# A change to a kernel

A Trainium2 kernel in raw Bass. Each change is traced through the code before it is run; then its result is given, and at the end why.

## The inputs

From the reference program:

~~~python
D_MODEL = 1024
BATCH = 1
SEQ = 512
DEPTH = 2
DEC_BATCH = 1
DEC_SEQ = 512
PAST_LEN = 128
N_META = 16
GRID_W = 64
Q_BLOCK = 128
RMS_EPS = 1e-6
ROPE_THETA = 10000.0
MLA_HEADS = 4
MLA_Q_RANK = 384
MLA_KV_RANK = 256
MLA_NOPE = 128
MLA_ROPE = 64
MLA_V = 128
MLA_QK = MLA_NOPE + MLA_ROPE
CONV_DIM = D_MODEL // 2
CONV_WIDTH = 3
IN0_SPLITS = (MLA_Q_RANK, MLA_KV_RANK, MLA_ROPE, CONV_DIM, CONV_DIM, CONV_DIM)
IN0_DIM = MLA_Q_RANK + MLA_KV_RANK + MLA_ROPE + 3 * CONV_DIM
MIX0_DIM = MLA_HEADS * MLA_V + CONV_DIM
GQA_Q_HEADS = 8
GQA_KV_HEADS = 2
GQA_GROUP = GQA_Q_HEADS // GQA_KV_HEADS
GQA_HEAD_DIM = 128
AXIAL_DIM = GQA_HEAD_DIM // 2
IN1_DIM = (GQA_Q_HEADS + 2 * GQA_KV_HEADS) * GQA_HEAD_DIM
MIX1_DIM = GQA_Q_HEADS * GQA_HEAD_DIM
FFN_HIDDEN = ((8 * D_MODEL + 3 * 256 - 1) // (3 * 256)) * 256
N_EVEN = (DEPTH + 1) // 2
N_ODD = DEPTH // 2
kernel_name = 'hybrid_mla_conv_gqa_axial_encoder'
_drawn_inputs = setup_inputs
def setup_inputs(seed: int = 0) -> dict:
    key = jax.random.key(seed)
    ks = jax.random.split(key, 22)
    def dense(k, shape, fan_in):
        return jax.random.normal(k, shape, jnp.float32) * fan_in ** -0.5
    def gain(k, shape):
        return 1.0 + 0.02 * jax.random.normal(k, shape, jnp.float32)
    return {
        'x_prompt': jax.random.normal(ks[0], (BATCH, SEQ, D_MODEL), jnp.float32),
        'x_sample': jax.random.normal(ks[1], (DEC_BATCH, DEC_SEQ, D_MODEL), jnp.float32),
        'meta_tokens': jax.random.normal(ks[2], (N_META, D_MODEL), jnp.float32),
        'mix_norm_g': gain(ks[3], (DEPTH, D_MODEL)),
        'ffn_norm_g': gain(ks[4], (DEPTH, D_MODEL)),
        'mla_w_in': dense(ks[5], (N_EVEN, D_MODEL, IN0_DIM), D_MODEL),
        'mla_q_a_g': gain(ks[6], (N_EVEN, MLA_Q_RANK)),
        'mla_kv_a_g': gain(ks[7], (N_EVEN, MLA_KV_RANK)),
        'mla_w_uq': dense(ks[8], (N_EVEN, MLA_Q_RANK, MLA_HEADS * MLA_QK), MLA_Q_RANK),
        'mla_w_ukv': dense(ks[9], (N_EVEN, MLA_KV_RANK, MLA_HEADS * (MLA_NOPE + MLA_V)), MLA_KV_RANK),
        'mla_q_g': gain(ks[10], (N_EVEN, MLA_QK)),
        'mla_k_g': gain(ks[11], (N_EVEN, MLA_QK)),
        'conv_w': dense(ks[12], (N_EVEN, CONV_WIDTH, CONV_DIM), CONV_WIDTH),
        'even_w_out': dense(ks[13], (N_EVEN, MIX0_DIM, D_MODEL), MIX0_DIM),
        'gqa_w_qkv': dense(ks[14], (N_ODD, D_MODEL, IN1_DIM), D_MODEL),
        'gqa_q_g': gain(ks[15], (N_ODD, GQA_HEAD_DIM)),
        'gqa_k_g': gain(ks[16], (N_ODD, GQA_HEAD_DIM)),
        'odd_w_out': dense(ks[17], (N_ODD, MIX1_DIM, D_MODEL), MIX1_DIM),
        'ffn_w1': dense(ks[18], (DEPTH, D_MODEL, FFN_HIDDEN), D_MODEL),
        'ffn_w3': dense(ks[19], (DEPTH, D_MODEL, FFN_HIDDEN), D_MODEL),
        'ffn_w2': dense(ks[20], (DEPTH, FFN_HIDDEN, D_MODEL), FFN_HIDDEN),
    }
def setup_inputs(seed=0):
    import zlib
    import numpy as np
    out = dict(_drawn_inputs(seed))
    spreads = {}
    factors = {'ffn_norm_g': 3.177,
     'mla_q_a_g': 8.0,
     'mla_kv_a_g': 8.0,
     'mla_q_g': 8.0,
     'mla_k_g': 8.0,
     'gqa_q_g': 24.251,
     'gqa_k_g': 23.796}
    for name, (base, spread) in spreads.items():
        noise = np.random.default_rng([zlib.crc32(name.encode()), seed]).standard_normal(out[name].shape)
        drawn = base * np.exp(spread * noise) if base else spread * noise
        out[name] = jnp.asarray(drawn.astype(out[name].dtype))
    for name, factor in factors.items():
        out[name] = (out[name] * factor).astype(out[name].dtype)
    return out
~~~

## The kernel

This version passes the check below. Parts that the changes do not touch are left out, as marked.

~~~python
from contextlib import ExitStack
import numpy as np
import concourse.bass as bass
from concourse import mybir
F32 = mybir.dt.float32
F32R = mybir.dt.float32r
I32 = mybir.dt.int32
ALU = mybir.AluOpType
ACT = mybir.ActivationFunctionType
AXIS_X = mybir.AxisListType.X
P = 128
SEQS = 2
META = 16
SEQ = 512
LEN = META + SEQ
TOKENS = SEQS * LEN
D = 1024
KC = D // P
MAIN = SEQ // P
TILES = MAIN + 1
NT = SEQS * TILES
EPS = 1e-6
HALF = LEN // 2
Q_RANK, KV_RANK, ROPE, NOPE, VDIM = 384, 256, 64, 128, 128
QK = NOPE + ROPE
HEADS0 = 4
CONV = 512
CONV_CHUNKS = CONV // P
LAT = Q_RANK + KV_RANK + ROPE
HEADS1, KV_HEADS1, HD = 8, 2, 128
HIDDEN = 2816
# ... lines 32 to 37 stand in the diff
    s, j = divmod(tile, TILES)
    return s * LEN + (META + j * P if j < MAIN else 0)
def line_table():
    freq = np.float32(10000.0) ** (-np.arange(0, ROPE, 2, dtype=np.float32) / np.float32(ROPE))
    out = np.zeros((P, TILES, 2, ROPE // 2), np.float32)
    for j in range(TILES):
        pos = (np.arange(P) + (META + j * P if j < MAIN else 0)).astype(np.float32)
# ... lines 45 to 47 left out
def axial_table():
    freq = np.float32(10000.0) ** (-np.arange(0, 64, 2, dtype=np.float32) / np.float32(64))
    out = np.zeros((P, TILES, 2, 2, 32), np.float32)
# ... lines 51 to 57 left out
def program(nc, x_prompt, x_sample, meta_tokens, mix_norm_g, ffn_norm_g, mla_w_in, mla_q_a_g, mla_kv_a_g,
# ... lines 59 to 61 left out
    with ctx:
# ... lines 63 to 65 left out
        def sem(name):
            in_use.append(nc.alloc_semaphore(name=name))
            return in_use[-1]
# ... lines 69 to 76 left out
        w_hi = sb("w_hi", [P, 4 * UNIT], F32R)
        w_lo = sb("w_lo", [P, 4 * UNIT], F32R)
# ... lines 79 to 83 left out
        stage = sb("stage", [P, 3 * UNIT])
        ident = sb("ident", [P, P])
        rope = sb("rope", [P, TILES * 128])
        gain_cols = sb("gain_cols", [P, 4 * KC + 3 * CONV_CHUNKS])
        gain_rows = sb("gain_rows", [P, Q_RANK + KV_RANK + 2 * QK])
        tmp = sb("tmp", [P, UNIT])
        stat = sb("stat", [P, 132])
        mean_col = sb("mean_col", [P, 1])
        PS = ctx.enter_context(nc.psum_tensor("PS", [P, 8, 512], F32))
# ... lines 93 to 100 left out
        V, A, G, T = nc.vector, nc.scalar, nc.gpsimd, nc.tensor
        def product(out, a_hi, a_lo, b_hi, b_lo, first, last):
            T.matmul(out, a_lo, b_hi, start=first, stop=False)
            T.matmul(out, a_hi, b_lo, start=False, stop=False)
            return T.matmul(out, a_hi, b_hi, start=False, stop=last)
# ... lines 106 to 120 left out
        def load_phase():
            const_in, gains_in, x_in = sem("const_in"), sem("gains_in"), [sem(f"x_in{i}") for i in range(9)]
            made, turned, gains_t, h_copied = sem("made"), sem("turned"), sem("gains_t"), sem("h_copied")
            h_copied_act, squared, summed = sem("h_copied_act"), sem("h0_squared"), sem("h0_summed")
# ... lines 125 to 127 left out
            with nc.Block() as block:
                @block.sync
                def _(sp):
                    for i in range(8):
                        src = (x_prompt, x_sample)[i // 4][0]
                        sp.dma_start(x_rows[:, i, :], src[(i % 4) * P:(i % 4 + 1) * P, :]).then_inc(x_in[i], 16)
                @block.scalar
                def _(act):
                    act.dma_start(meta_rows, meta_tokens).then_inc(x_in[8], 16)
                    for n, (src, l) in enumerate(((mix_norm_g, 0), (ffn_norm_g, 0), (mix_norm_g, 1), (ffn_norm_g, 1))):
                        act.dma_start(stage[KC * n:KC * (n + 1), 0:P],
                                      src[l].rearrange("(c p) -> c p", p=P)).then_inc(gains_in, 16)
                    act.dma_start(stage[4 * KC:4 * KC + 12, 0:P],
                                  conv_w[0].rearrange("j (c p) -> (j c) p", p=P)).then_inc(gains_in, 16)
                    act.dma_start(rope[:, 0:TILES * ROPE], line_rope).then_inc(const_in, 16)
                    at = 0
                    for src, n in ((mla_q_a_g, Q_RANK), (mla_kv_a_g, KV_RANK), (mla_q_g, QK), (mla_k_g, QK)):
                        act.dma_start(gain_rows[:, at:at + n], src[0].partition_broadcast(P)).then_inc(const_in, 16)
                        at += n
                    for c in range(KC):
                        act.wait_ge(turned, 2 * c + 3)
                        A.activation(h[:, c, LEN + META:2 * LEN], PS[:, (2 * c + 1) % 6, :], ACT.Copy).then_inc(h_copied_act, 1)
# ... lines 150 to 154 left out
                def _(pool):
                    G.memset(ident[:, :], 0.0).then_inc(made, 1)
                    G.memset(mean_col[:, :], 1.0 / D).then_inc(made, 1)
# ... lines 158 to 207 left out
        class Norm:
# ... lines 209 to 214 left out
            def round_x(self, g):
                t0, n = self.groups[g]
                for c in range(KC):
                    A.activation(x_hi[:, c, t0:t0 + n], h[:, c, t0:t0 + n], ACT.Copy,
                                 scale=self.gain[:, c:c + 1]).then_inc(self.x_rounded, 1)
# ... lines 220 to 241 left out
            def turn_rstd(self, pe):
                pe.wait_ge(self.rstd_ready, 1)
                for i in self.tiles:
                    t0 = token_column(i)
                    n = META if i % TILES == MAIN else P
                    bank, col = divmod(t0, 400)
# ... lines 248 to 250 left out
            def copy_rows(self, dve, link):
# ... lines 252 to 254 left out
                for a, b in cuts:
                    bank = a // 400
# ... lines 257 to 261 left out
        def gates_steps():
# ... lines 263 to 268 left out
            units = 3 * CONV_CHUNKS
# ... lines 270 to 296 left out
            def scalar(act, round_piece):
                for n in range(units + 4):
                    at = slice((n % 3) * UNIT, (n % 3 + 1) * UNIT)
# ... lines 300 to 405 left out
        ckv = hT[:, NT * 512:NT * 832].rearrange("p (i n) -> p i n", i=NT)
        q_tok0 = wide[:, 0:NT * 768].rearrange("p (i n) -> p i n", i=NT)
        v_tok0 = mid[:, 0:NT * 512].rearrange("p (i n) -> p i n", i=NT)
# ... lines 409 to 423 left out
        def latents_phase(gates):
# ... lines 425 to 486 left out
            with nc.Block() as block:
# ... lines 488 to 497 left out
                def _(act):
                    gates.scalar(act, round_piece)
                    for n in range(2 * NT):
# ... lines 501 to 510 left out
                        if e:
                            A.activation(no_use[0][:, Q_RANK:Q_RANK + ROPE], PS[:, n % 4, KV_RANK:KV_RANK + ROPE], ACT.Square,
                                         scale=rstd[:, i:i + 1], accum_out=kr_ssq[:, i:i + 1])
# ... lines 514 to 559 left out
                def _(pe):
# ... lines 561 to 574 left out
                    for n in range(2 * NT + 1):
                        if n < 2 * NT:
# ... lines 577 to 579 left out
                            for k in range(rank[n // NT] // P):
                                at = (n % 2) * Q_RANK + k * P
# ... lines 582 to 668 left out
        v_tok1 = mid[:, NT * 256:NT * 512].rearrange("p (i n) -> p i n", i=NT)
        q_tok1 = wide[:, :].rearrange("p (i n) -> p i n", i=8)
        def qkv_phase():
            loaded = [sem(f"p_loaded{i}") for i in range(3)]
            rounded, split, done, copied, squared, summed, scaled, normed = (
                sem(f"p_{x}") for x in ("rounded", "split", "done", "copied", "squared", "summed", "scaled", "normed"))
            consts = sem("p_consts")
# ... lines 676 to 679 left out
            def rows(i):
                return (i // TILES) * MAIN + i % TILES
            with nc.Block() as block:
                @block.sync
                def _(sp):
                    for n in range(12):
# ... lines 686 to 692 left out
                        if n == 2:
                            sp.dma_start(rope[:, :], axial_rope).then_inc(consts, 16)
                            sp.dma_start(gain_rows[:, 0:HD], gqa_q_g[0].partition_broadcast(P)).then_inc(consts, 16)
                            sp.dma_start(gain_rows[:, HD:2 * HD], gqa_k_g[0].partition_broadcast(P)).then_inc(consts, 16)
                    sp.wait_ge(consts, 48)
                @block.scalar
                def _(act):
                    def round_block(block_):
                        for n in range(4 * block_, 4 * block_ + 4):
# ... lines 702 to 704 left out
                            A.activation(w_hi[:, (n % 4) * UNIT:(n % 4 + 1) * UNIT],
                                         stage[:, (n % 3) * UNIT:(n % 3 + 1) * UNIT], ACT.Copy).then_inc(rounded, 1)
# ... lines 707 to 711 left out
                    for n, (b, i) in enumerate(work):
                        past = 3 * sum(n >= e - 1 for e in ends)
                        act.wait_ge(done, n + 1 + past)
                        if b == 2:
                            A.activation(v_tok1[:, i, :], PS[:, n % 6, 256:512], ACT.Copy, scale=rstd[:, i:i + 1])
                            out = k_tok1[:, i, :]
                            A.activation(out, PS[:, n % 6, 0:256], ACT.Copy, scale=rstd[:, i:i + 1]).then_inc(copied, 1)
                        else:
                            out = q_tok1[:, rows(i), b * 512:(b + 1) * 512]
                            A.activation(out, PS[:, n % 6, :], ACT.Copy, scale=rstd[:, i:i + 1]).then_inc(copied, 1)
# ... lines 722 to 724 left out
                def _(pool):
                    def split_block(block_):
                        for n in range(4 * block_, 4 * block_ + 4):
                            pool.wait_ge(rounded, n + 1)
                            w = slice((n % 4) * UNIT, (n % 4 + 1) * UNIT)
                            G.tensor_tensor(w_lo[:, w], stage[:, (n % 3) * UNIT:(n % 3 + 1) * UNIT],
                                            w_hi[:, w].bitcast(F32), ALU.subtract).then_inc(split, 1)
                    split_block(0)
                    pool.wait_ge(consts, 48)
                    for n, (b, i) in enumerate(work):
                        if n + 2 in ends[:2]:
                            split_block(ends.index(n + 2) + 1)
                        heads = 2 if b == 2 else 4
# ... lines 738 to 742 left out
                        G.tensor_tensor(tmp[:, 0:heads * HD], out, out, ALU.mult).then_inc(squared, 1)
                        pool.wait_ge(squared, n + 1)
                        o = out.rearrange("p (h n) -> p h n", h=heads)
                        G.tensor_tensor(o, o, gain.unsqueeze(1).broadcast_to([P, heads, HD]), ALU.mult).then_inc(scaled, 1)
# ... lines 747 to 766 left out
                def _(dve):
# ... lines 768 to 773 left out
                    for n, (b, i) in enumerate(work):
                        heads = 2 if b == 2 else 4
# ... lines 776 to 784 left out
                        if n + 1 in (NT, len(work)):
                            dve.wait_ge(summed, n + 1)
                            sums, m = (rn_k, 2 * NT) if n + 1 == NT else (rn_q, 64)
                            link(V.tensor_scalar(v_stat[:, 0:m], sums[:, 0:m], 1.0 / HD, EPS, ALU.mult, ALU.add))
                            rsqrt(link, v_stat[:, 0:m], sums[:, 0:m], t_stat[:, 0:m])
        def rope_qk(dve, link, xs, table, heads):
            for axis in range(2):
                rope_heads(dve, link, xs[:, :, axis:axis + 1, :, :], table[:, 0, axis:axis + 1, :],
                           table[:, 1, axis:axis + 1, :], tmp[:, 512:1024] if heads == 4 else tmp[:, 512:768], heads, 1, 32)
        def load_output_unit(sp, w_out, n, loaded):
            sp.dma_start(stage[:, (n % 2) * UNIT:(n % 2 + 1) * UNIT].rearrange("p (k m) -> p k m", k=KC),
                         w_out[0].rearrange("(k p) m -> p k m", p=P)[:, :, n * P:(n + 1) * P]).then_inc(loaded, 16)
        def attention_phase(layer, w_out, w_out_loaded):
# ... lines 798 to 804 stand in the diff
            units = [(s, hd) for s in range(SEQS) for hd in range(heads)]
            q_tiles = [(106 * j, min(106, LEN - 106 * j)) for j in range(5)] if L0 else [(P * j, P) for j in range(MAIN)]
            q_groups = [(0, 1, 2), (3, 4)] if L0 else [(0, 1), (2, 3)]
            group_of = {j: g for g, js in enumerate(q_groups) for j in js}
            q_len, q_meta = (LEN, META) if L0 else (SEQ, 0)
            tiles = [(u, j) for u in range(len(units)) for j in range(len(q_tiles))]
            def new_keys(u):
                return units[u][1] % group == 0
            keys_before = [sum(new_keys(v) for v in range(u)) for u in range(len(units) + 1)]
            def closes_group(n):
                return tiles[n][1] == q_groups[group_of[tiles[n][1]]][-1]
            def closes_output(n):
                return closes_group(n) if L0 else tiles[n][1] == len(q_tiles) - 1
            outputs_before = [sum(closes_output(m) for m in range(n)) for n in range(len(tiles) + 1)]
            groups_before = [sum(closes_group(m) for m in range(n)) for n in range(len(tiles) + 1)]
            (staged_k, staged_q, turned, hi_ready, lo_ready, v_rounded, v_split, scored, maxed,
             exped, normalised, p_turned, out_done, out_hi, out_lo, neg, recip) = (
                sem(f"a{layer}_{x}") for x in (
# ... lines 823 to 832 stand in the diff
            else:
                homes = [(s_hi, s_lo, 0), (s_hi, s_lo, TOKENS)]
            kq = []
            for hi, lo, at in homes:
# ... lines 837 to 845 stand in the diff
                return kq[b][0], v_parts[b]
            def queries_of(u):
                return kq[u % 2][1]
            def preparation(u):
                return ([("k", u, c) for c in range(nd) if new_keys(u)] + [("q", u, c) for c in range(nd)] +
                        ([("tail", u, 0)] if new_keys(u) or L0 else []))
            lag = 2
            start_items, items_at = [], {}
            for u in range(len(units)):
                items = preparation(u)
                first = u * (len(tiles) // len(units))
                for m, what in enumerate(items):
                    at = first - 3 - (len(items) - 1 - m)
# ... lines 859 to 867 left out
            turn = {what: m for m, what in enumerate(order)}
            evacs = list(start_items)
            for n in range(len(tiles) + lag):
                evacs += items_at.get(n - 1, [])
                if n >= lag:
                    evacs.append(("p", n - lag, 0))
                    if closes_group(n - lag):
                        evacs.append(("ptail", n - lag, 0))
            when = {what: m + 1 for m, what in enumerate(evacs)}
            def group_columns(n):
                js = q_groups[group_of[tiles[n][1]]]
                return q_tiles[js[0]][0], sum(q_tiles[j][1] for j in js)
            def out_columns(n):
                t0, width = group_columns(n)
                return (0, width) if L0 else (t0, width)
            def groups_for(n):
                return groups_before[n] - 1
            def out_of(n):
# ... lines 886 to 923 stand in the diff
                        prepared[what] = len(prepared) + 1
                def all_prepared(u):
                    return prepared[preparation(u)[-1]]
                @block.sync
                def _(sp):
# ... lines 929 to 934 stand in the diff
                        def load_conv(i):
                            sp.dma_start(x_hi[:, 4 + i, :].bitcast(F32), conv_hi[i]).then_inc(loads, 16)
                            sp.dma_start(x_lo[:, 4 + i, :].bitcast(F32), conv_lo[i]).then_inc(loads, 16)
                        load_conv(2)
                        load_conv(3)
                        sp.wait_ge(staged_k, len(units))
                        for c in range(KC):
                            sp.dma_start(h[:, c, :], h_spill[c]).then_inc(loads, 16)
                        load_next()
                        sp.wait_ge(scored, len(tiles) - len(q_tiles))
                        load_conv(0)
                        load_conv(1)
# ... lines 947 to 952 stand in the diff
                            kh = hd // group
                            i0 = s * TILES
                            if keys_before[u]:
                                pool.wait_ge(turned, all_prepared(u - 1))
                            rn = rn_k[:, 0:NT * (HEADS0 if L0 else KV_HEADS1)].rearrange("p (i h) -> p i h", i=NT)[
                                :, i0:i0 + TILES, kh:kh + 1]
# ... lines 959 to 966 stand in the diff
                        if u:
                            pool.wait_ge(turned, all_prepared(u - 1))
                        n = TILES if L0 else MAIN
                        if L0:
                            src = q_tok0[:, s * TILES:(s + 1) * TILES, hd * QK:(hd + 1) * QK]
                            rn = rn_q[:, 0:NT * HEADS0].rearrange("p (i h) -> p i h", i=NT)[:, s * TILES:(s + 1) * TILES, hd:hd + 1]
# ... lines 973 to 993 stand in the diff
                        if j == len(q_tiles) - 1 and u + 1 < len(units):
                            split_values(u + 1)
                @block.scalar
                def _(act):
                    def round_values(u):
                        if keys_before[u] >= 2:
                            first = next(v for v in range(u) if keys_before[v + 1] == keys_before[u])
                            act.wait_ge(out_done, first * len(q_groups))
                        A.activation(keys_of(u)[1][0], values(u), ACT.Copy).then_inc(v_rounded, 1)
                    def round_bank(what):
                        src, hi, _ = bank_source(what)
                        if what[0] in ("p", "ptail"):
                            act.wait_ge(p_turned, what[1] + 1)
                            if groups_for(what[1]) > 0:
                                act.wait_ge(out_done, groups_for(what[1]))
                        else:
                            act.wait_ge(turned, prepared[what])
                        A.activation(hi, src, ACT.Copy).then_inc(hi_ready, 1)
                    def round_item(what):
                        if what[0] != "tail":
# ... lines 1014 to 1020 stand in the diff
                        hi, _, size = out_of(n)
                        act.wait_ge(out_done, groups_before[n] + 1)
                        A.activation(hi, PS[:, 7, 0:size], ACT.Copy).then_inc(out_hi, 1)
                    def exponentials(n):
                        rows = q_tiles[tiles[n][1]][1]
                        b = n % 3
                        act.wait_ge(neg, n + 1)
                        if n >= 3:
                            act.wait_ge(p_turned, n - 2)
                        A.activation(probs[b][0:rows, :].rearrange("p (b t) -> p b t", b=2),
# ... lines 1031 to 1039 stand in the diff
                        for what in items_at.get(n - 1, []):
                            round_item(what)
# ... lines 1042 to 1048 stand in the diff
                            round_values(tiles[n + 1][0])
                @block.tensor
                def _(pe):
                    def use_bank(m):
                        if m >= 2:
                            pe.wait_ge(lo_ready, when[order[m - 2]])
                    def prepare(what):
                        kind, u, c = what
# ... lines 1057 to 1078 stand in the diff
                        k, q = keys_of(u)[0], queries_of(u)
                        t0, m = q_tiles[j]
                        if n >= 2:
# ... lines 1082 to 1097 stand in the diff
                            T.transpose(PS[:, 4 + turn[("p", n, 0)] % 2, c * P:c * P + m], p[0:m, c * P:(c + 1) * P],
# ... lines 1099 to 1105 stand in the diff
                        o0, _ = out_columns(n)
                        v, p = keys_of(u)[1], probs_T
# ... lines 1108 to 1121 stand in the diff
                    for n in range(len(tiles) + lag + 3):
                        if lag <= n < len(tiles) + lag:
                            turn_probs(n - lag)
                        if n + 1 < len(tiles):
                            scores(n + 1)
                        for what in items_at.get(n, []):
                            prepare(what)
                        m = n - lag - 1
                        if 0 <= m < len(tiles) and closes_group(m):
# ... lines 1131 to 1141 stand in the diff
                        if what[0] != "tail":
# ... lines 1143 to 1150 stand in the diff
                        dve.wait_ge(out_hi, outputs_before[n] + 1)
                        V.tensor_tensor(lo, PS[:, 7, 0:size], hi.bitcast(F32), ALU.subtract).then_inc(out_lo, 1)
                    def maximum(n):
                        rows = q_tiles[tiles[n][1]][1]
                        b = n % 3
                        dve.wait_ge(scored, n + 1)
                        if n >= 3:
                            dve.wait_ge(exped, n - 2)
                        V.tensor_reduce(maxes[0:rows, b:b + 1], PS[0:rows, 2 * (n % 2):2 * (n % 2) + 2, 0:HALF],
                                        mybir.AxisListType.XY, ALU.max).then_inc(maxed, 1)
                        dve.wait_ge(maxed, n + 1)
                        V.tensor_scalar(maxes[0:rows, b:b + 1], maxes[0:rows, b:b + 1], -scale, None,
                                        ALU.mult).then_inc(neg, 1)
                    def invert(n):
                        rows = q_tiles[tiles[n][1]][1]
                        b = n % 3
                        dve.wait_ge(exped, n + 1)
                        V.reciprocal(denominators[0:rows, b:b + 1], denominators[0:rows, b:b + 1]).then_inc(recip, 1)
                    for what in start_items:
                        split_item(what)
                    for n in range(len(tiles) + lag + 3):
                        if 1 <= n <= len(tiles):
                            invert(n - 1)
                        if n < len(tiles):
                            maximum(n)
                        if n >= lag + 3 and closes_output(n - lag - 3):
                            finish(n - lag - 3)
                        for what in items_at.get(n - 1, []):
                            split_item(what)
                        if lag <= n < len(tiles) + lag:
                            split_bank(("p", n - lag, 0))
                        if lag <= n < len(tiles) + lag and closes_group(n - lag):
                            split_bank(("ptail", n - lag, 0))
        def output_phase(name, w_out, loaded, groups, following):
            ng = len(groups)
            banks = 6 if ng == 3 else 8
            rounded, split, done, added, squared, summed = (
                sem(f"{name}_{x}") for x in ("rounded", "split", "done", "added", "squared", "summed"))
            with nc.Block() as block:
# ... lines 1190 to 1201 left out
                def _(act):
                    for n in range(KC):
# ... lines 1204 to 1206 left out
                        A.activation(w_hi[:, (n % 4) * UNIT:(n % 4 + 1) * UNIT],
                                     stage[:, (n % 2) * UNIT:(n % 2 + 1) * UNIT], ACT.Copy).then_inc(rounded, 1)
# ... lines 1209 to 1217 left out
                def _(pool):
                    for n in range(KC):
                        at = slice((n % 4) * UNIT, (n % 4 + 1) * UNIT)
                        pool.wait_ge(rounded, n + 1)
                        G.tensor_tensor(w_lo[:, at], stage[:, (n % 2) * UNIT:(n % 2 + 1) * UNIT],
                                        w_hi[:, at].bitcast(F32), ALU.subtract).then_inc(split, 1)
# ... lines 1224 to 1226 left out
                def _(pe):
                    for n in range(KC):
                        at = slice((n % 4) * UNIT, (n % 4 + 1) * UNIT)
# ... lines 1230 to 1251 left out
        class Start:
            def __init__(self, name, layer):
                self.loaded = [sem(f"{name}_loaded{i}") for i in range(3)]
                self.rounded, self.split = sem(f"{name}_rounded"), sem(f"{name}_split")
# ... lines 1256 to 1260 left out
            def round(self, act, n):
                at = slice(n * UNIT, (n + 1) * UNIT)
                act.wait_ge(self.loaded[n], 16)
                A.activation(w_hi[:, at], stage[:, at], ACT.Copy).then_inc(self.rounded, 1)
            def split_unit(self, pool, n):
                at = slice(n * UNIT, (n + 1) * UNIT)
                pool.wait_ge(self.rounded, n + 1)
                G.tensor_tensor(w_lo[:, at], stage[:, at], w_hi[:, at].bitcast(F32), ALU.subtract).then_inc(self.split, 1)
        def ffn_phase(name, layer, groups, norm_number, squares_after, start):
# ... lines 1270 to 1274 left out
            done, drained, silued, multiplied, u_rounded, u_split = (
                sem(f"{name}_{x}") for x in ("done", "drained", "silued", "multiplied", "u_rounded", "u_split"))
            norm = Norm(name, norm_number, groups)
            squared, summed = sem(f"{name}_squared"), sem(f"{name}_summed")
# ... lines 1279 to 1289 left out
            with nc.Block() as block:
                @block.sync
                def _(sp):
# ... lines 1293 to 1295 left out
                    def load_down(pair, half, slot):
                        src = ffn_w2[layer][bass.ds(pair, 2 * P), half * 512:(half + 1) * 512]
                        sp.dma_start(stage[:, slot * UNIT:(slot + 1) * UNIT].rearrange("p (k m) -> p k m", k=2),
                                     src.rearrange("(k p) m -> p k m", p=P)).then_inc(loaded[slot], 16)
# ... lines 1300 to 1318 left out
                def _(act):
                    def round_unit(slot, arrived):
                        act.wait_ge(loaded[slot], arrived)
                        at = slice(slot * UNIT, (slot + 1) * UNIT)
# ... lines 1323 to 1365 left out
                def _(pool):
                    def split_unit(slot, count):
                        at = slice(slot * UNIT, (slot + 1) * UNIT)
# ... lines 1369 to 1386 left out
                def _(pe):
                    def up(unit, slot, q0, base):
                        at = slice(slot * UNIT, (slot + 1) * UNIT)
# ... lines 1390 to 1402 left out
                    def down(unit, slot, q0, base):
                        at = slice(slot * UNIT, (slot + 1) * UNIT)
# ... lines 1405 to 1546 left out
~~~

## The check

Each version is built for the chip and then run in the instruction-level simulator with its race detector on. The run must end, and the outputs must be finite and agree with the reference within bounds. A version can fail by a data race, a semaphore race, a deadlock, NaN or inf, wrong values, a read of memory that it has not written, or a refusal by the build. The simulator fills memory that was never written with NaN and refuses most reads of bytes that still belong to an earlier tile.

## Change 1, to the kernel above

~~~diff
--- before.py
+++ after.py
@@ -32,6 +32,7 @@
 FC = HIDDEN // P
 PAIRS = FC // 2
 UNIT = 1024
+TAIL = 96
 THREE = [(352 * g, 352) for g in range(3)]
 TWO = [(LEN * s + META, SEQ) for s in range(SEQS)]
 def token_column(tile):
@@ -798,7 +799,7 @@
             L0 = layer == 0
             nd = 2 if L0 else 1
             width = QK if L0 else HD
-            dims = [(0, NOPE), (NOPE, QK)] if L0 else [(0, HD)]
+            staged_width = nd * P
             heads = HEADS0 if L0 else HEADS1
             group = 1 if L0 else HEADS1 // KV_HEADS1
             scale = float(width) ** -0.5
@@ -823,10 +824,13 @@
                     "staged_k", "staged_q", "turned", "hi_ready", "lo_ready", "v_rounded",
                     "v_split", "scored", "maxed", "exped", "normalised", "p_turned", "out_done", "out_hi",
                     "out_lo", "neg", "recip"))
-            loads = sem(f"a{layer}_loads")
-            k_stage = stage[:, 0:TILES * width].rearrange("p (j n) -> p j n", j=TILES)
-            q_stage = stage[:, 960:960 + TILES * width].rearrange("p (j n) -> p j n", j=TILES)
-            probs = [stage[:, 1920:1920 + LEN], stage[:, 1920 + LEN:1920 + 2 * LEN], tmp[:, 0:LEN]]
+            loads, tail_in, tail_rounded, tail_split = (sem(f"a{layer}_{x}") for x in ("loads", "tail_in", "tail_rounded", "tail_split"))
+            repeated = sem(f"a{layer}_repeated")
+            tail_clear = sem(f"a{layer}_tail_clear")
+            k_stage = stage[:, 0:TILES * staged_width].rearrange("p (j n) -> p j n", j=TILES)
+            q_stage = stage[:, 1280:1280 + TILES * staged_width].rearrange("p (j n) -> p j n", j=TILES)
+            probs = [rope[:, 0:LEN], tmp[:, 0:LEN], gain_rows[:, 0:LEN]]
+            meta_probs = [tmp[:, LEN + TAIL * b:LEN + TAIL * (b + 1)] for b in range(3)]
             if L0:
                 homes = [(x_hi[:, 4:6, :].rearrange("p c t -> p (c t)"), x_lo[:, 4:6, :].rearrange("p c t -> p (c t)"), 0),
                          (s_hi, s_lo, 0)]
@@ -837,9 +841,16 @@
                 per = nd * LEN
                 kq.append([[m[:, at + a:at + a + per].rearrange("p (c t) -> p c t", c=nd) for m in (hi, lo)]
                            for a in (0, per)])
-            probs_T = [m[:, 0:TILES * q_len].rearrange("p (c t) -> p c t", c=TILES) for m in (w_hi, w_lo)]
-            v_parts = [[m[:, 2688 + 640 * b:2688 + 640 * (b + 1)].rearrange("p (c n) -> p c n", c=TILES)
+            probs_T = [m[:, 0:MAIN * q_len].rearrange("p (c t) -> p c t", c=MAIN) for m in (w_hi, w_lo)]
+            v_parts = [[m[:, 2112 + 512 * b:2112 + 512 * (b + 1)].rearrange("p (c n) -> p c n", c=MAIN)
                         for m in (w_hi, w_lo)] for b in range(2)]
+            p_tail = w_lo[0:TAIL, 3136:3136 + q_len]
+            n_kv = heads // group
+            v_cols = n_kv * VDIM
+            tail_raw = gain_rows[0:TAIL, 0:SEQS * v_cols]
+            tail_seen = tail_raw.rearrange("p (n d) -> p n d", d=VDIM)
+            tail_at = [(w_hi, 3136 + VDIM * i) if i < 7 else (w_lo, 3664 + VDIM * (i - 7)) for i in range(SEQS * n_kv)]
+            v_tails = [m[0:TAIL, at:at + VDIM] for m, at in tail_at]
             maxes, denominators = stat[:, 0:3], stat[:, 4:7]
             def keys_of(u):
                 b = (keys_before[u] + new_keys(u) - 1) % 2
@@ -886,38 +897,54 @@
                 s, hd = units[tiles[n][0]]
                 t0, width = group_columns(n) if L0 else (META, SEQ)
                 return x_hi[:, hd, s * LEN + t0:s * LEN + t0 + width], x_lo[:, hd, s * LEN + t0:s * LEN + t0 + width], width
+            def stacked(c):
+                return L0 and c == 1
             def bank_source(what):
                 kind, u, c = what
                 if kind in ("k", "q"):
-                    d = dims[c][1] - dims[c][0]
                     hi, lo = keys_of(u)[0] if kind == "k" else queries_of(u)
                     t0 = 0 if kind == "k" else q_meta
-                    return PS[0:d, 4 + turn[what] % 2, :], hi[0:d, c, t0:t0 + SEQ], lo[0:d, c, t0:t0 + SEQ]
-                hi, lo = probs_T
+                    src, hi, lo = PS[:, 4 + turn[what] % 2, :], hi[:, c, t0:t0 + SEQ], lo[:, c, t0:t0 + SEQ]
+                    if kind == "q" and stacked(c):
+                        lo = hi
+                    return src, hi, lo
                 if kind == "p":
+                    hi, lo = probs_T
                     t0, n = q_tiles[tiles[u][1]]
                     src = PS[:, 4 + turn[what] % 2, :].rearrange("p (c t) -> p c t", c=MAIN)[:, :, 0:n]
-                    return src, hi[:, 0:MAIN, t0:t0 + n], lo[:, 0:MAIN, t0:t0 + n]
+                    return src, hi[:, :, t0:t0 + n], lo[:, :, t0:t0 + n]
                 t0, n = group_columns(u)
-                return PS[0:META, 6, 0:n], hi[0:META, MAIN, t0:t0 + n], lo[0:META, MAIN, t0:t0 + n]
+                return PS[0:TAIL, 6, 0:n], p_tail[:, t0:t0 + n], p_tail[:, t0:t0 + n]
+            def lower_part(what):
+                src, hi, lo = bank_source(what)
+                if what[0] == "q" and stacked(what[2]):
+                    return src[64:P], hi[64:P], lo[64:P]
+                if what[0] == "ptail":
+                    return src[32:64], hi[32:64], lo[32:64]
+                return src, hi, lo
             def tail_sources(u):
                 out = []
                 bank = 4 + turn[("tail", u, 0)] % 2
-                for c, (a, b) in enumerate(dims):
-                    d = b - a
+                for c in range(nd):
                     if new_keys(u):
                         hi, lo = keys_of(u)[0]
-                        out.append((PS[0:d, bank, c * META:(c + 1) * META], hi[0:d, c, SEQ:LEN], lo[0:d, c, SEQ:LEN]))
+                        out.append((PS[:, bank, c * META:(c + 1) * META], hi[:, c, SEQ:LEN], lo[:, c, SEQ:LEN], 0))
                     if L0:
                         hi, lo = queries_of(u)
-                        out.append((PS[0:d, bank, (2 + c) * META:(3 + c) * META], hi[0:d, c, 0:META], lo[0:d, c, 0:META]))
+                        if stacked(c):
+                            lo = hi
+                        out.append((PS[:, bank, (2 + c) * META:(3 + c) * META], hi[:, c, 0:META], lo[:, c, 0:META],
+                                    64 if stacked(c) else 0))
                 return out
             with nc.Block() as block:
                 def values(u):
                     s, hd = units[u]
                     kh = hd // group
                     v = v_tok0 if L0 else v_tok1
-                    return v[:, s * TILES:(s + 1) * TILES, kh * VDIM:(kh + 1) * VDIM]
+                    return v[:, s * TILES:s * TILES + MAIN, kh * VDIM:(kh + 1) * VDIM]
+                def tail_of(u):
+                    s, hd = units[u]
+                    return v_tails[s * n_kv + hd // group]
                 prepared = {}
                 for what in order:
                     if what[0] != "p":
@@ -929,6 +956,12 @@
                     def load_next():
                         sp.wait_ge(turned, all_prepared(len(units) - 1))
                         load_output_unit(sp, w_out, 0, w_out_loaded)
+                    v = v_tok0 if L0 else v_tok1
+                    sp.wait_ge(tail_clear, 1)
+                    for s in range(SEQS):
+                        for row in range(0, TAIL, 32):
+                            sp.dma_start(tail_raw[row:row + META, s * v_cols:(s + 1) * v_cols],
+                                         v[0:META, s * TILES + MAIN, :]).then_inc(tail_in, 16)
                     if not L0:
                         load_next()
                     if L0:
@@ -947,6 +980,8 @@
                         sp.wait_ge(loads, 16 * (2 * CONV_CHUNKS + KC))
                 @block.gpsimd
                 def _(pool):
+                    def twice(staged):
+                        return staged[:, :, NOPE:NOPE + 2 * ROPE].rearrange("p j (w n) -> p j w n", w=2)
                     def stage_heads(u):
                         s, hd = units[u]
                         if new_keys(u):
@@ -959,8 +994,11 @@
                             if L0:
                                 G.tensor_tensor(k_stage[:, :, 0:NOPE], k_nope[:, i0:i0 + TILES, kh * NOPE:(kh + 1) * NOPE],
                                                 rn.broadcast_to([P, TILES, NOPE]), ALU.mult)
-                                G.tensor_tensor(k_stage[:, :, NOPE:QK], ckv[:, i0:i0 + TILES, KV_RANK:KV_RANK + ROPE],
-                                                rn.broadcast_to([P, TILES, ROPE]), ALU.mult).then_inc(staged_k, 1)
+                                G.tensor_tensor(twice(k_stage),
+                                                ckv[:, i0:i0 + TILES, KV_RANK:KV_RANK + ROPE].unsqueeze(2).broadcast_to(
+                                                    [P, TILES, 2, ROPE]),
+                                                rn.unsqueeze(3).broadcast_to([P, TILES, 2, ROPE]),
+                                                ALU.mult).then_inc(staged_k, 1)
                             else:
                                 G.tensor_tensor(k_stage[:, :, :], k_tok1[:, i0:i0 + TILES, kh * HD:(kh + 1) * HD],
                                                 rn.broadcast_to([P, TILES, HD]), ALU.mult).then_inc(staged_k, 1)
@@ -973,21 +1011,32 @@
                         else:
                             src = q_tok1[:, s * MAIN:(s + 1) * MAIN, hd * HD:(hd + 1) * HD]
                             rn = rn_q[:, :].rearrange("p (i h) -> p i h", i=8)[:, s * MAIN:(s + 1) * MAIN, hd:hd + 1]
-                        G.tensor_tensor(q_stage[:, 0:n, :], src, rn.broadcast_to([P, n, width]), ALU.mult).then_inc(staged_q, 1)
+                        staged = G.tensor_tensor(q_stage[:, 0:n, 0:P], src[:, :, 0:P], rn.broadcast_to([P, n, P]), ALU.mult)
+                        if L0:
+                            staged = G.tensor_tensor(twice(q_stage),
+                                                     src[:, :, NOPE:QK].unsqueeze(2).broadcast_to([P, n, 2, ROPE]),
+                                                     rn.unsqueeze(3).broadcast_to([P, n, 2, ROPE]), ALU.mult)
+                        staged.then_inc(staged_q, 1)
                     def split_values(u):
                         if new_keys(u):
                             pool.wait_ge(v_rounded, keys_before[u] + 1)
                             G.tensor_tensor(keys_of(u)[1][1], values(u), keys_of(u)[1][0].bitcast(F32),
                                             ALU.subtract).then_inc(v_split, 1)
+                    G.memset(tail_raw, 0.0).then_inc(tail_clear, 1)
                     stage_heads(0)
                     split_values(0)
                     stage_heads(1)
+                    pool.wait_ge(tail_rounded, 1)
+                    for i, v_tail in enumerate(v_tails):
+                        last = G.tensor_tensor(v_tail[64:TAIL, :], tail_seen[64:TAIL, i, :],
+                                               v_tail[64:TAIL, :].bitcast(F32), ALU.subtract)
+                    last.then_inc(tail_split, 1)
                     for n, (u, j) in enumerate(tiles):
                         b = n % 3
                         rows = q_tiles[j][1]
                         pool.wait_ge(recip, n + 1)
-                        G.tensor_tensor(probs[b][0:rows, :], probs[b][0:rows, :],
-                                        denominators[0:rows, b:b + 1].broadcast_to([rows, LEN]),
+                        G.tensor_tensor(probs[b][0:rows, 0:SEQ], probs[b][0:rows, 0:SEQ],
+                                        denominators[0:rows, b:b + 1].broadcast_to([rows, SEQ]),
                                         ALU.mult).then_inc(normalised, 1)
                         if j == (2 if L0 else 1) and u + 2 < len(units):
                             stage_heads(u + 2)
@@ -1014,7 +1063,7 @@
                             round_bank(what)
                             return
                         act.wait_ge(turned, prepared[what])
-                        for src, hi, _ in tail_sources(what[1]):
+                        for src, hi, _, _ in tail_sources(what[1]):
                             last = A.activation(hi, src, ACT.Copy)
                         last.then_inc(hi_ready, 1)
                     def finish(n):
@@ -1031,9 +1080,20 @@
                                      PS[0:rows, 2 * (n % 2):2 * (n % 2) + 2, 0:HALF], ACT.Exp,
                                      bias=maxes[0:rows, b:b + 1], scale=scale,
                                      accum_out=denominators[0:rows, b:b + 1]).then_inc(exped, 1)
+                    def repeat_meta(n):
+                        rows = q_tiles[tiles[n][1]][1]
+                        b = n % 3
+                        act.wait_ge(recip, n + 1)
+                        A.activation(meta_probs[b][0:rows, :].rearrange("p (r t) -> p r t", t=META),
+                                     probs[b][0:rows, SEQ:LEN].unsqueeze(1).broadcast_to([rows, TAIL // META, META]),
+                                     ACT.Copy, scale=denominators[0:rows, b:b + 1]).then_inc(repeated, 1)
                     round_values(0)
                     for what in start_items:
                         round_item(what)
+                    act.wait_ge(tail_in, 16 * 6)
+                    for i, v_tail in enumerate(v_tails):
+                        last = A.activation(v_tail, tail_seen[:, i, :], ACT.Copy)
+                    last.then_inc(tail_rounded, 1)
                     for n in range(len(tiles) + lag + 3):
                         if n >= lag + 3 and closes_output(n - lag - 3):
                             finish(n - lag - 3)
@@ -1042,7 +1102,11 @@
                         if lag <= n < len(tiles) + lag:
                             round_bank(("p", n - lag, 0))
                         if n < len(tiles):
+                            if n == 2:
+                                act.wait_ge(tail_split, 1)
                             exponentials(n)
+                        if 1 <= n <= len(tiles):
+                            repeat_meta(n - 1)
                         if lag <= n < len(tiles) + lag and closes_group(n - lag):
                             round_bank(("ptail", n - lag, 0))
                         if n + 1 < len(tiles) and tiles[n + 1][0] != tiles[n][0] and new_keys(tiles[n + 1][0]):
@@ -1057,22 +1121,21 @@
                         use_bank(turn[what])
                         bank = 4 + turn[what] % 2
                         if kind == "tail":
-                            for c, (a, b) in enumerate(dims):
+                            for c in range(nd):
                                 if new_keys(u):
-                                    last = T.transpose(PS[0:b - a, bank, c * META:(c + 1) * META], k_stage[0:META, MAIN, a:b],
-                                                       ident[0:META, 0:META])
+                                    last = T.transpose(PS[:, bank, c * META:(c + 1) * META],
+                                                       k_stage[0:META, MAIN, c * P:(c + 1) * P], ident[0:META, 0:META])
                                 if L0:
-                                    last = T.transpose(PS[0:b - a, bank, (2 + c) * META:(3 + c) * META],
-                                                       q_stage[0:META, MAIN, a:b], ident[0:META, 0:META])
+                                    last = T.transpose(PS[:, bank, (2 + c) * META:(3 + c) * META],
+                                                       q_stage[0:META, MAIN, c * P:(c + 1) * P], ident[0:META, 0:META])
                         else:
                             if kind == "k":
                                 pe.wait_ge(staged_k, keys_before[u] + 1)
                             else:
                                 pe.wait_ge(staged_q, u + 1)
-                            a, b = dims[c]
                             for j in range(MAIN):
-                                last = T.transpose(PS[0:b - a, bank, j * P:(j + 1) * P],
-                                                   (k_stage if kind == "k" else q_stage)[:, j, a:b], ident[:, :])
+                                last = T.transpose(PS[:, bank, j * P:(j + 1) * P],
+                                                   (k_stage if kind == "k" else q_stage)[:, j, c * P:(c + 1) * P], ident[:, :])
                         last.then_inc(turned, 1)
                     def scores(n):
                         u, j = tiles[n]
@@ -1082,16 +1145,19 @@
                             pe.wait_ge(exped, n - 1)
                         pe.wait_ge(lo_ready, when[preparation(u)[-1]])
                         for half in range(2):
-                            for c, (a, b) in enumerate(dims):
-                                d = b - a
-                                last = product(PS[0:m, 2 * (n % 2) + half, 0:HALF], q[0][0:d, c, t0:t0 + m],
-                                               q[1][0:d, c, t0:t0 + m], k[0][0:d, c, half * HALF:(half + 1) * HALF],
-                                               k[1][0:d, c, half * HALF:(half + 1) * HALF], c == 0, c == nd - 1)
+                            out = PS[0:m, 2 * (n % 2) + half, 0:HALF]
+                            keys = slice(half * HALF, (half + 1) * HALF)
+                            last = product(out, q[0][:, 0, t0:t0 + m], q[1][:, 0, t0:t0 + m], k[0][:, 0, keys],
+                                           k[1][:, 0, keys], True, not L0)
+                            if L0:
+                                T.matmul(out, q[0][:, 1, t0:t0 + m], k[1][:, 1, keys], start=False, stop=False)
+                                last = T.matmul(out, q[0][:, 1, t0:t0 + m], k[0][:, 1, keys], start=False, stop=True)
                         last.then_inc(scored, 1)
                     def turn_probs(n):
                         m = q_tiles[tiles[n][1]][1]
                         at = q_tiles[tiles[n][1]][0] - group_columns(n)[0]
                         pe.wait_ge(normalised, n + 1)
+                        pe.wait_ge(repeated, n + 1)
                         use_bank(turn[("p", n, 0)])
                         p = probs[n % 3]
                         for c in range(MAIN):
@@ -1099,7 +1165,9 @@
                                         ident[0:m, 0:m])
                         if n and closes_group(n - 1):
                             pe.wait_ge(lo_ready, when[("ptail", n - 1, 0)])
-                        T.transpose(PS[0:META, 6, at:at + m], p[0:m, SEQ:LEN], ident[0:m, 0:m]).then_inc(p_turned, 1)
+                        T.transpose(PS[0:TAIL, 6, at:at + m],
+                                    meta_probs[n % 3][0:m, :],
+                                    ident[0:m, 0:m]).then_inc(p_turned, 1)
                     def output(n, chunks):
                         u = tiles[n][0]
                         q0, m = group_columns(n)
@@ -1108,14 +1176,15 @@
                         if 0 in chunks:
                             pe.wait_ge(lo_ready, when[("ptail", n, 0)])
                             pe.wait_ge(v_split, keys_before[u] + new_keys(u))
+                            pe.wait_ge(tail_split, 1)
                             if outputs_before[n]:
                                 pe.wait_ge(out_lo, outputs_before[n])
                         for c in chunks:
-                            rows = META if c == MAIN else P
-                            last = product(PS[:, 7, o0:o0 + m], v[0][0:rows, c, :], v[1][0:rows, c, :],
-                                           p[0][0:rows, c, q0:q0 + m], p[1][0:rows, c, q0:q0 + m], c == 0, c == TILES - 1)
-                        if TILES - 1 in chunks:
-                            last.then_inc(out_done, 1)
+                            product(PS[:, 7, o0:o0 + m], v[0][:, c, :], v[1][:, c, :], p[0][:, c, q0:q0 + m],
+                                    p[1][:, c, q0:q0 + m], c == 0, False)
+                        if MAIN - 1 in chunks:
+                            T.matmul(PS[:, 7, o0:o0 + m], tail_of(u), p_tail[:, q0:q0 + m], start=False,
+                                     stop=True).then_inc(out_done, 1)
                     for what in start_items:
                         prepare(what)
                     scores(0)
@@ -1131,11 +1200,11 @@
                             output(m, [0])
                         m = n - lag - 2
                         if 0 <= m < len(tiles) and closes_group(m):
-                            output(m, [1, 2, 3, 4])
+                            output(m, [1, 2, 3])
                 @block.vector
                 def _(dve):
                     def split_bank(what):
-                        src, hi, lo = bank_source(what)
+                        src, hi, lo = lower_part(what)
                         dve.wait_ge(hi_ready, when[what])
                         V.tensor_tensor(lo, src, hi.bitcast(F32), ALU.subtract).then_inc(lo_ready, 1)
                     def split_item(what):
@@ -1143,8 +1212,8 @@
                             split_bank(what)
                             return
                         dve.wait_ge(hi_ready, when[what])
-                        for src, hi, lo in tail_sources(what[1]):
-                            last = V.tensor_tensor(lo, src, hi.bitcast(F32), ALU.subtract)
+                        for src, hi, lo, a in tail_sources(what[1]):
+                            last = V.tensor_tensor(lo[a:], src[a:], hi[a:].bitcast(F32), ALU.subtract)
                         last.then_inc(lo_ready, 1)
                     def finish(n):
                         hi, lo, size = out_of(n)
~~~

### Trace

1. Hunks in order.
- `TAIL = 96` is added.
- `dims` gives way to `staged_width = nd * P`: 256 in layer 0, 128 in layer 1.
- New semaphores `tail_in`, `tail_rounded`, `tail_split`, `repeated`, `tail_clear`. `k_stage` widens, `q_stage` moves to `stage` column 1280, `probs` moves to `rope`, `tmp`, `gain_rows`; `meta_probs` is new in `tmp`.
- `probs_T` and `v_parts` shrink to 4 chunks; new `p_tail` (`w_lo`), `tail_raw` (`gain_rows`), `v_tails` (`w_hi`, `w_lo`).
- `bank_source`, `lower_part`, `tail_sources` use 128 partitions, a stacked rope chunk, and PSUM bank 6 rows 0:96.
- `values` drops the meta tile; `tail_of` is new.
- Sync: six SBUF-to-SBUF DMAs into `tail_raw` after `tail_clear`.
- Pool: rope columns staged twice; memset of `tail_raw`; split of `v_tail[64:96]`; normalisation only over 0:512.
- Scalar: `repeat_meta`, rounding of `v_tails`, a wait on `tail_split` at n == 2.
- Tensor: full-width transposes, two matmuls for the rope chunk, a 96-row transpose, one tail matmul.
- Vector: subtraction over the lower part only.

2. Do the layouts overlap? Layer 0: `k_stage` 0:1280, `q_stage` 1280:2560, inside 3072. Layer 1: 0:640 and 1280:1920. In `w_hi`/`w_lo` (4096 columns): `probs_T` 0:2112, `v_parts` 2112:3136, `p_tail` `w_lo` 3136:3664, `v_tails` 0..6 `w_hi` 3136:4032, tail 7 `w_lo` 3664:3792. `tmp`: `probs[1]` 0:528, `meta_probs` 528:816. `rope` holds 640 columns, `gain_rows` 1024; `tail_raw` needs 2·512 = 1024 in layer 0, 2·256 = 512 in layer 1. One alias is left: `probs[2]` and `tail_raw`, both in `gain_rows` (step 5).

3. Does the output-weight load hit the staging? `load_output_unit(sp, w_out, 0, …)` writes `stage` 0:1024, that is `k_stage` only, after `turned >= all_prepared(len(units) - 1)`. All staged tiles are transposed by then.

4. Are `rope` and `gain_rows` still needed later? The layer-1 `qkv_phase` reloads `rope[:, :]` and `gain_rows[:, 0:2*HD]`. Layer 0's gains are used in `latents_phase`, before attention. `rope_qk` for layer 1 uses `rope` and `tmp[:, 512:1024]`; its call site is left out, and no call appears in the printed attention block.

5. The `tail_raw` chain. Pool `memset(tail_raw)` → `tail_clear` → six DMAs (s = 0, 1; rows 0, 32, 64), each +16 → `act.wait_ge(tail_in, 16 * 6)`. 96 is the full count, so no partial meeting. Scalar reads `tail_seen[:, i, :]`, rows 0:96, all covered by the memset → `tail_rounded` → pool reads rows 64:96 and rewrites `v_tail[64:96]` → `tail_split`. First write of `probs[2]` is `exponentials(2)`, behind `act.wait_ge(tail_split, 1)`, which also follows scalar's own reads through `tail_rounded`. The DMA source, `v[0:META, s*TILES+MAIN, :]`, is 16×512 or 16×256, matching `v_cols`, written in the previous block. Closed.

6. Can the new waits deadlock? Pool before `tail_rounded`: `stage_heads(0)`, `split_values(0)` (needs `round_values(0)`, scalar's first act), `stage_heads(1)` (needs `turned >= all_prepared(0)`). Unit 0's items lie at `at <= -3`, so they are start items, prepared by PE first; `use_bank` needs `lo_ready` from start items, which scalar rounds before `tail_in`. Sync's DMAs come before its other waits. `repeat_meta(n-1)` waits `recip >= n`; vector's `invert(n-1)` opens trip n and needs only `exped >= n` and vector's trip n-1, whose `hi_ready` came from scalar's trip n-1. PE `turn_probs(m)` at trip m+2 needs `repeated >= m+1`, given on scalar's trip m+1, after `exponentials(m+1)`, whose `scores(m+1)` PE issued on trip m. No cycle.

7. Reuse of `meta_probs[b]` and `probs[b]`. `repeat_meta(n)` overwrites what the transpose of tile n-3 read; `exponentials(n)` earlier waited `p_turned >= n-2`, which that transpose increments. `exponentials(n+3)` rewrites `probs[b][:, 512:528]` and `denominators[b]`, read by `repeat_meta(n)`: it waits `p_turned >= n+1`, and `turn_probs(n)` waited `repeated >= n+1`. `repeat_meta` reads the exp output after `recip`, which follows `exped`. Pool writes only columns 0:512, scalar reads 512:528: disjoint. Ordered.

8. Bank 6 and `p_tail`. The transpose writes `PS[0:96, 6, at:at+m]` from an [m, 96] input with `ident[0:m, 0:m]`. Reads cover rows 0:96, columns 0:n, all written by the group's tiles (318 or 210 in layer 0, 256 in layer 1). Scalar copies after `p_turned`; vector reads rows 32:64 after `hi_ready`, in place on `p_tail[32:64]`; the next group's transpose waits `lo_ready >= when[ptail]`. Overwriting `p_tail` against the tail matmul of an earlier unit: `round_bank` waits `out_done >= groups_before - 1`, which covers the group two back, the last user of the same columns; `out_done` now sits on that tail matmul, last in PE order. The Trainium skill, "TensorE: Matmul & The Clock Gate", says matmuls end in program order.

9. Tail arithmetic. `p_tail` rows: 0:32 hi, 32:64 lo, 64:96 hi, each holding the 16 meta probabilities twice. `v_tail` rows: 0:16 hi, 32:48 hi, 64:80 lo, zero elsewhere. The sum is hi·hi + lo·hi + hi·lo, the three terms of `product`. The probabilities carry the reciprocal through `scale`. `tail_of(u)` = s·n_kv + kh matches `tail_seen` column i·128: layer 1, s = 1, kh = 1 gives 384 = 256 + 128. Correct.

10. Rope arithmetic. Chunk 1 after the transpose holds rope dims on rows 0:64 and again on 64:128. Query: rows 64:128 become lo in place, giving [hi; lo]. Keys: `k[0]` = [hi; hi], `k[1]` = [lo; lo]. The two matmuls give (hi+lo)·k_lo + (hi+lo)·k_hi, all four terms. `q[1][:, 1]` is never written now and never read. The meta query columns get the same treatment with `a = 64`. Column order is unchanged.

11. Accumulation flags. Scores: `start=True` on the first matmul only, stop on the last. Output: start at c == 0, four chunks, tail matmul with `stop=True` in the call holding chunk 3; one `out_done` per group, as before.

12. Operand legality. Tail matmul: K = 96 from partition 0, both operands F32R views. Partition starts 32 and 64 with 32 or 64 rows are quadrant-aligned. Pool's `tensor_tensor` has both SBUF inputs starting at 64 and touches no PSUM. Vector's takes one PSUM input, which the Trainium skill, "PSUM — Partial Sum Buffer", allows. The zero-step inputs are element steps in later dims, four dims at most. The tail matmul's F32R operands are all written by engines, not by the DMA. Five extra semaphores per layer are added; how `in_use` is released is left out.

13. Same-engine neighbours. Pool's two `q_stage` writes are disjoint (0:128, 128:256) with the increment on the second; each core serves its own partitions in FIFO order, and completion needs all eight cores. Scalar's eight `v_tail` copies are disjoint, on a FIFO queue, with the increment on the last. PSUM `tail` banks now use all 128 rows, all written by the wider transposes.

14. Weighing. No printed line shows an unordered access, a cycle, an unwritten read or a wrong term. The riskiest new access is the write of `probs[2]` over `tail_raw` in `gain_rows`, closed by `act.wait_ge(tail_split, 1)` at n == 2. Residual risk lies in the semaphore total and the unseen `rope_qk` call site. The version is expected to pass.

Verdict before the run: it passes the check (chance of passing: 72 in 100).

### Result

The version failed with a data race.

~~~text
RaceCondition: Serialization hazard (Pool instruction with Q7 core 4 reading SBUF partitions 64-79 then Pool instruction with Q7 core 0 reading SBUF partitions 64-79): the earlier instruction is Pool instruction #72 and engine Pool is only synchronized with Pool instructions through #70 when the current instruction issues; two Q7 cores both reading, or both writing, the same 16 SBUF partitions at the same time can corrupt data and hang the Pool engine (seen on trn2 hardware). Make the Pool engine wait for the earlier instruction's completion before it issues the current one.
Earlier instruction:
I-3351 :  PL TensorTensor out=[dt.float32@stage_set+1408:[[3072, 128], [256, 5], [1, 128]]] in=[dt.float32@wide_set+320:[[8192, 128], [768, 5], [0, 2], [1, 64]], dt.float32@rn_all_set+1:[[104, 128], [4, 5], [0, 2], [0, 64]]] op=AluOpType.mult  update:S[a0_staged_q]++1
Current instruction:
I-3353 :  PL TensorTensor wait:S[a0_tail_rounded]>=1 out=[dt.float32r@w_hi_set+265280:[[4096, 32], [1, 128]]] in=[dt.float32@gain_rows_set+65536:[[1024, 32], [1, 128]], dt.float32@w_hi_set+265280:[[4096, 32], [1, 128]]] op=AluOpType.subtract 
~~~

## Trying a fix

The message sets Pool instruction #72, the `twice(q_stage)` product of `stage_heads(1)`, beside the first `v_tail[64:TAIL, :]` subtraction. Pool counts its cores from the operand's start partition: #72 starts at 0, so core 4 reads partitions 64-79; the subtraction starts at 64, so core 0 reads them. Its only wait, `tail_rounded`, orders Pool through #70. The line `v_tail[64:TAIL, :]` in the change set this off. `stage_heads(1)` raises `staged_q` to 2 on #72, so waiting for 2 supplies the missing order. The same slip stands behind the loop: the first normalisation over `probs[b][0:rows, 0:SEQ]` starts at partition 0, and its wait on `recip` does not cover the subtractions. A Pool wait on `tail_split` mends that. Widening the subtraction to row 0 would spoil the high rows.

~~~diff
--- before.py
+++ after.py
@@ -1027,4 +1027,5 @@
                     split_values(0)
                     stage_heads(1)
+                    pool.wait_ge(staged_q, 2)
                     pool.wait_ge(tail_rounded, 1)
                     for i, v_tail in enumerate(v_tails):
@@ -1032,4 +1033,5 @@
                                                v_tail[64:TAIL, :].bitcast(F32), ALU.subtract)
                     last.then_inc(tail_split, 1)
+                    pool.wait_ge(tail_split, 1)
                     for n, (u, j) in enumerate(tiles):
                         b = n % 3
~~~

Both shifts of the core mapping, from start 0 to 64 and back, now have a completion wait between them. The eight subtractions share one mapping among themselves. Each new wait counts increments that Pool has already issued, two on `staged_q` in either layer and one on `tail_split`, so neither can deadlock, and no semaphore is added. The remaining risk is a second fault in the tail or rope path that this early stop hid; the recounted orders and sums make that less likely. Chance of passing: 82 in 100.

The patched version passed the check.

The run confirms that the reported hazard is gone and that no other fault is left in the simulator; the patched version was not run on a chip. The patch cures the fault and keeps the whole change. It gives up Pool's overlap at the two crossings. The wait on `tail_split` was not tested alone. "Behind the loop" is wrong: the first normalisation is in the loop's first trip, after the subtractions. "The eight subtractions" holds for layer 0 only: layer 1 has `SEQS * n_kv` = 4.

## Why change 1 failed

Two Q7 cores that both read, or both write, the same 16 partitions at the same time are a hazard even on different bytes; the rule comes from the message. The Trainium skill, "GPSIMD Engine Reference", agrees that consecutive Pool instructions are no barrier between cores. Before the change every printed Pool instruction of the attention block started at partition 0. On trn2 such a meeting has been seen to corrupt data and hang the engine; whether it occurs depends on timing.

The trace in hindsight. Step 13 went wrong: "each core serves its own partitions in FIFO order, and completion needs all eight cores". It paired the two `q_stage` writes with each other, for which the claim holds because both start at partition 0. It never paired the tail split with `stage_heads(1)` before it or with the first normalisation after it. Its count of "eight `v_tail` copies" is also right for layer 0 only, since layer 1 has four; the failure does not turn on that. Step 12 noted that "Pool's `tensor_tensor` has both SBUF inputs starting at 64" and treated that as legality only.

Step 5 ordered the split's data correctly, which was not the issue.

Step 14's "No printed line shows an unordered access" is false under the message's rule. The `gain_rows` alias that it ranked riskiest stands in the patched version too, behind the same `act.wait_ge(tail_split, 1)`.

To carry over. When a change adds a Pool instruction that starts at another partition than the Pool instructions around it, check that Pool waits for completion of the earlier Pool instructions that cover those partitions from another start, even if both only read and the bytes differ. Check the way back to the old start as well. A wait on another engine's semaphore counts only if it follows the increment of the earlier instruction, or of a Pool compute instruction or drain issued after it.
